# Start-up of the tensor engine: warm-up operand, PSUM placement of the rotary frequency column, and the point where the angle inputs are transposed

A Trainium2 kernel in raw Bass, reviewed for correctness before it was run.

## The reference

~~~python
import jax, jax.numpy as jnp
from jax import lax
import numpy as np
D_MODEL = 1024
BATCH = 1
SEQ = 256
DEPTH = 1
D_MIX = D_MODEL
GLA_HEADS = 4
GLA_HEAD_V = (D_MIX // 2) // GLA_HEADS
GLA_HEAD_K = GLA_HEAD_V // 2
GLA_GATE_RANK = 16
GLA_GATE_TAU = 16.0
GLA_CHUNK = 64
MOBA_HEADS = 4
MOBA_HEAD_DIM = (D_MIX - GLA_HEADS * GLA_HEAD_V) // MOBA_HEADS
MOBA_BLOCK = 256
MOBA_TOPK = 3
MOBA_QUERY_GROUP = 8
ROPE_THETA = 10000.0
D_FF = -(-8 * D_MODEL // (3 * 256)) * 256
EPS = 1e-6
GLA_QK = GLA_HEADS * GLA_HEAD_K
GLA_V = GLA_HEADS * GLA_HEAD_V
MOBA_W = MOBA_HEADS * MOBA_HEAD_DIM
IN_SIZES = (GLA_QK, GLA_QK, GLA_V, GLA_V, GLA_GATE_RANK, MOBA_W, MOBA_W, MOBA_W)
IN_OFFSETS = tuple(int(o) for o in np.cumsum((0,) + IN_SIZES))
D_IN_PROJ = IN_OFFSETS[-1]
kernel_name = "hymba_gla_moba_hybrid_block"
def rms_norm(x, gain):
    xf = x.astype(jnp.float32)
    y = xf * lax.rsqrt(jnp.mean(xf * xf, axis=-1, keepdims=True) + EPS)
    return (y * gain.astype(jnp.float32)).astype(x.dtype)
def rotary(x, positions):
    half = x.shape[-1] // 2
    inv_freq = jnp.power(ROPE_THETA, -jnp.arange(half, dtype=jnp.float32) / half)
    ang = positions.astype(jnp.float32)[:, :, None] * inv_freq
    cos = jnp.cos(ang)[:, None]
    sin = jnp.sin(ang)[:, None]
    xf = x.astype(jnp.float32)
    x1, x2 = xf[..., :half], xf[..., half:]
    return jnp.concatenate([x1 * cos - x2 * sin, x2 * cos + x1 * sin], axis=-1).astype(x.dtype)
def gla_chunked(q, k, v, log_a):
    B, H, S, dk = q.shape
    dv = v.shape[-1]
    nc = S // GLA_CHUNK
    rs = lambda t: t.reshape(B, H, nc, GLA_CHUNK, t.shape[-1])
    q = rs(q) * (dk ** -0.5)
    k = rs(k)
    v = rs(v)
    b = jnp.cumsum(rs(log_a), axis=3)
    b_last = b[:, :, :, -1:, :]
    q_dec = q * jnp.exp(b)
    k_inv = k * jnp.exp(-b)
    causal = jnp.tril(jnp.ones((GLA_CHUNK, GLA_CHUNK), dtype=bool))
    a = jnp.where(causal, jnp.einsum('bhncd,bhnsd->bhncs', q_dec, k_inv), 0.0)
    o_intra = jnp.einsum('bhncs,bhnsv->bhncv', a, v)
    k_to_end = k * jnp.exp(b_last - b)
    u = jnp.einsum('bhncd,bhncv->bhndv', k_to_end, v)
    chunk_decay = jnp.exp(b_last[:, :, :, 0, :])
    def step(state, inp):
        d, u_c = inp
        return d[..., None] * state + u_c, state
    _, s_prev = lax.scan(step, jnp.zeros((B, H, dk, dv), jnp.float32),
                         (jnp.moveaxis(chunk_decay, 2, 0), jnp.moveaxis(u, 2, 0)))
    s_prev = jnp.moveaxis(s_prev, 0, 2)
    o_inter = jnp.einsum('bhncd,bhndv->bhncv', q_dec, s_prev)
    return (o_intra + o_inter).reshape(B, H, S, dv)
def moba_attention(q, k, v):
    B, H, S, dh = q.shape
    nb = -(-S // MOBA_BLOCK)
    s_pad = nb * MOBA_BLOCK
    pad = ((0, 0), (0, 0), (0, s_pad - S), (0, 0))
    q_p, k_p, v_p = jnp.pad(q, pad), jnp.pad(k, pad), jnp.pad(v, pad)
    kb = k_p.reshape(B, H, nb, MOBA_BLOCK, dh)
    vb = v_p.reshape(B, H, nb, MOBA_BLOCK, dh)
    k_mean = jnp.mean(kb.astype(jnp.float32), axis=3)
    gate = jnp.einsum('bhsd,bhnd->bhsn', q_p.astype(jnp.float32), k_mean)
    q_blk = jnp.arange(s_pad) // MOBA_BLOCK
    past = jnp.arange(nb)[None, :] < q_blk[:, None]
    gate = jnp.where(past, gate, -jnp.inf)
    top = min(MOBA_TOPK, nb)
    _, sel = lax.top_k(gate, top)
    sel_valid = sel < q_blk[None, None, :, None]
    scale = dh ** -0.5
    bi = jnp.arange(B)[:, None, None, None]
    hi = jnp.arange(H)[None, :, None, None]
    G = MOBA_QUERY_GROUP
    def group(gi):
        start = gi * G
        qg = lax.dynamic_slice_in_dim(q_p, start, G, axis=2)
        selg = lax.dynamic_slice_in_dim(sel, start, G, axis=2)
        validg = lax.dynamic_slice_in_dim(sel_valid, start, G, axis=2)
        k_sel = kb[bi, hi, selg]
        v_sel = vb[bi, hi, selg]
        s_sel = jnp.einsum('bhgd,bhgnkd->bhgnk', qg, k_sel).astype(jnp.float32) * scale
        s_sel = jnp.where(validg[..., None], s_sel, -jnp.inf).reshape(B, H, G, top * MOBA_BLOCK)
        own = start // MOBA_BLOCK
        k_own = lax.dynamic_slice_in_dim(k_p, own * MOBA_BLOCK, MOBA_BLOCK, axis=2)
        v_own = lax.dynamic_slice_in_dim(v_p, own * MOBA_BLOCK, MOBA_BLOCK, axis=2)
        s_own = jnp.einsum('bhgd,bhkd->bhgk', qg, k_own).astype(jnp.float32) * scale
        qpos = start + jnp.arange(G)
        kpos = own * MOBA_BLOCK + jnp.arange(MOBA_BLOCK)
        s_own = jnp.where(kpos[None, :] <= qpos[:, None], s_own, -jnp.inf)
        p = jax.nn.softmax(jnp.concatenate([s_sel, s_own], axis=-1), axis=-1)
        p_sel = p[..., :top * MOBA_BLOCK].reshape(B, H, G, top, MOBA_BLOCK).astype(v.dtype)
        p_own = p[..., top * MOBA_BLOCK:].astype(v.dtype)
        return (jnp.einsum('bhgnk,bhgnkd->bhgd', p_sel, v_sel)
                + jnp.einsum('bhgk,bhkd->bhgd', p_own, v_own))
    out = lax.map(group, jnp.arange(s_pad // G))
    out = jnp.transpose(out, (1, 2, 0, 3, 4)).reshape(B, H, s_pad, dh)
    return out[:, :, :S]
def setup_inputs(seed: int = 0) -> dict:
    key = jax.random.key(seed)
    ks = jax.random.split(key, 16)
    f32 = jnp.float32
    nrm = lambda k, shape, fan: jax.random.normal(k, shape, f32) * (fan ** -0.5)
    gain = lambda k, shape: 1.0 + 0.02 * jax.random.normal(k, shape, f32)
    x = jax.random.normal(ks[0], (BATCH, SEQ, D_MODEL), f32)
    offsets = jax.random.randint(ks[1], (BATCH, 1), 0, 1024, dtype=jnp.int32)
    positions = (offsets + jnp.arange(SEQ, dtype=jnp.int32)[None, :]).astype(jnp.int32)
    return {
        "x": x,
        "positions": positions,
        "norm1_gain": gain(ks[2], (DEPTH, D_MODEL)),
        "w_in": nrm(ks[3], (DEPTH, D_MODEL, D_IN_PROJ), D_MODEL),
        "w_gate_up": nrm(ks[4], (DEPTH, GLA_GATE_RANK, GLA_QK), GLA_GATE_RANK),
        "b_gate": 0.1 * jax.random.normal(ks[5], (DEPTH, GLA_QK), f32),
        "gla_out_gain": gain(ks[6], (DEPTH, GLA_HEAD_V)),
        "moba_out_gain": gain(ks[7], (DEPTH, MOBA_HEAD_DIM)),
        "w_out": nrm(ks[8], (DEPTH, D_MIX, D_MODEL), D_MIX),
        "norm2_gain": gain(ks[9], (DEPTH, D_MODEL)),
        "w_ffn_gate": nrm(ks[10], (DEPTH, D_MODEL, D_FF), D_MODEL),
        "w_ffn_up": nrm(ks[11], (DEPTH, D_MODEL, D_FF), D_MODEL),
        "w_ffn_down": nrm(ks[12], (DEPTH, D_FF, D_MODEL), D_FF),
        "final_norm_gain": gain(ks[13], (D_MODEL,)),
    }
def reference(x, positions, norm1_gain, w_in, w_gate_up, b_gate, gla_out_gain, moba_out_gain,
              w_out, norm2_gain, w_ffn_gate, w_ffn_up, w_ffn_down, final_norm_gain):
    B, S, _ = x.shape
    dt = x.dtype
    to_heads = lambda t, h: t.reshape(B, S, h, -1).transpose(0, 2, 1, 3)
    for l in range(DEPTH):
        h = rms_norm(x, norm1_gain[l])
        proj = h @ w_in[l]
        parts = [proj[..., IN_OFFSETS[i]:IN_OFFSETS[i + 1]] for i in range(len(IN_SIZES))]
        gq, gk, gv, gr, g_low, mq, mk, mv = parts
        gate_logit = (g_low @ w_gate_up[l] + b_gate[l]).astype(jnp.float32)
        log_a = jax.nn.log_sigmoid(gate_logit) / GLA_GATE_TAU
        o_gla = gla_chunked(to_heads(gq, GLA_HEADS).astype(jnp.float32),
                            to_heads(gk, GLA_HEADS).astype(jnp.float32),
                            to_heads(gv, GLA_HEADS).astype(jnp.float32),
                            to_heads(log_a, GLA_HEADS)).astype(dt)
        o_gla = rms_norm(o_gla.transpose(0, 2, 1, 3), gla_out_gain[l])
        o_gla = (o_gla * jax.nn.silu(gr.reshape(B, S, GLA_HEADS, GLA_HEAD_V))).reshape(B, S, GLA_V)
        q_m = rotary(to_heads(mq, MOBA_HEADS), positions)
        k_m = rotary(to_heads(mk, MOBA_HEADS), positions)
        o_moba = moba_attention(q_m, k_m, to_heads(mv, MOBA_HEADS))
        o_moba = rms_norm(o_moba.transpose(0, 2, 1, 3), moba_out_gain[l]).reshape(B, S, MOBA_W)
        x = x + jnp.concatenate([o_gla, o_moba], axis=-1) @ w_out[l]
        h = rms_norm(x, norm2_gain[l])
        x = x + (jax.nn.silu(h @ w_ffn_gate[l]) * (h @ w_ffn_up[l])) @ w_ffn_down[l]
    return rms_norm(x, final_norm_gain)
_drawn_inputs = setup_inputs
def setup_inputs(seed=0):
    import zlib
    import numpy as np
    out = dict(_drawn_inputs(seed))
    spreads = {}
    factors = {'b_gate': 3.565,
     'gla_out_gain': 7.518,
     'moba_out_gain': 4.533,
     'norm2_gain': 4.757,
     'final_norm_gain': 2.75}
    for name, (base, spread) in spreads.items():
        noise = np.random.default_rng([zlib.crc32(name.encode()), seed]).standard_normal(out[name].shape)
        drawn = base * np.exp(spread * noise) if base else spread * noise
        out[name] = __import__('jax').numpy.asarray(drawn.astype(out[name].dtype))
    for name, factor in factors.items():
        out[name] = (out[name] * factor).astype(out[name].dtype)
    return out
~~~

## The kernel before

This version passed the check below.

Parts that the change does not touch are left out, as marked.

~~~python
from contextlib import ExitStack
import numpy as np
import concourse.bass as bass
from concourse import mybir
P = 128
SEQ, D = 256, 1024
T = SEQ // P
KC = D // P
HEADS = 4
DV = 128
DK = 64
PAIRS = HEADS // 2
MID = P // 2
RANK = 16
TAU = 16.0
QK = HEADS * DK
W = HEADS * DV
HALF = DV // 2
D_FF = 2816
EPS = 1e-6
ROPE_THETA = 10000.0
GQK, GV, GR, LOW, MQ, MK, MV = np.cumsum([0, 2 * QK, W, W, RANK, W, W]).tolist()
BLOCKS = (GQK, MQ, MK, MV, GV, GR)
FF = 256
PHASES = D_FF // FF
UNIT = 2048
RAW, RING = 3, 6
IN_UNITS, OUT_UNITS = 2 * len(BLOCKS), 4
EARLY = 2
PHASE0 = IN_UNITS + OUT_UNITS
UNITS = PHASE0 + 3 * PHASES
LOOPED = (PHASES - 3) // 2
LOW_COPIES = [P, KC, P // (2 * RANK), RANK]
SCALE = float(DV) ** -0.5
GATE_UP_BANKS = ((0, 3), (2, 1))
SQUARE = 32
QUADS = P // SQUARE
TURNED, MOVED = (0, 1), (2, 3)
GLA_TILES = 4 * PAIRS + PAIRS
MOBA_TILES = T * HEADS
X2T_BANKS = (3, 2)
X3_PARTS = ((0, 0, 512), (0, 512, 1024), (1, 0, 512), (1, 512, 768), (1, 768, 1024))
LAST_BANKS = (2, 0)
ROOT_D = float(D) ** -0.5
OUT1_DVE = ((0, 384), (384, 704))
OUT1_ACT = (704, 1024)
MASKED = -3.0e38
PI_BELOW = float(np.nextafter(np.float32(np.pi), np.float32(0)))
MAGIC = 1.5 * 2.0 ** 23
NORM1_ROW, NORM2_ROW, GLA_ROW, MOBA_ROW, GAIN_ROWS = 0, KC, 2 * KC, 2 * KC + 1, 2 * KC + 2
TWO_PI_BITS, TWO_PI_SCALE = 0x6487ED5110B4611A62633145C, 96
# ... lines 52 to 63 left out
def build_block(nc, x, positions, norm1_gain, w_in, w_gate_up, b_gate, gla_out_gain, moba_out_gain,
                w_out, norm2_gain, w_ffn_gate, w_ffn_up, w_ffn_down, final_norm_gain, inv_freq, out):
    f32, f32r, i32 = mybir.dt.float32, mybir.dt.float32r, mybir.dt.int32
    ALU = mybir.AluOpType
    ACT = mybir.ActivationFunctionType
    AX = mybir.AxisListType
    with ExitStack() as ctx:
        def sb(name, shape, dt=f32):
            return ctx.enter_context(nc.sbuf_tensor(name, [P, *shape], dt))
        def sem(name):
            return ctx.enter_context(nc.semaphore(name))
        acc = ctx.enter_context(nc.psum_tensor("acc", [P, 4, 512], f32))
        aux = ctx.enter_context(nc.psum_tensor("aux", [P, 4, 512], f32))
        raw = sb("raw", [RAW, UNIT])
        w_hi = sb("w_hi", [RING, UNIT], f32r)
        w_lo = sb("w_lo", [RING, UNIT], f32r)
        x_sb = sb("x_sb", [T, D])
        aT_hi = sb("aT_hi", [KC, SEQ], f32r)
        aT_lo = sb("aT_lo", [KC, SEQ], f32r)
        pT_hi = sb("pT_hi", [2, SEQ], f32r)
        pT_lo = sb("pT_lo", [2, SEQ], f32r)
        ident = sb("ident", [P])
        tri_mid = sb("tri_mid", [P], f32r)
        tri_cum = sb("tri_cum", [P], f32r)
# ... lines 88 to 96 left out
        pos_f = sb("pos_f", [T])
        cos_t = sb("cos_t", [T, HALF])
        sin_t = sb("sin_t", [T, HALF])
        ss = sb("ss", [2, T])
        ss_f = sb("ss_f", [len(X3_PARTS)])
# ... lines 102 to 107 left out
        rstd_h = sb("rstd_h", [2, 2 * HEADS])
        lowT = sb("lowT", [SEQ])
        glaT = sb("glaT", [GLA_TILES, P])
        state = sb("state", [HEADS, DV])
        row_max = sb("row_max", [2 * HEADS])
        neg_max = sb("neg_max", [2 * HEADS])
        row_sum = sb("row_sum", [2 * HEADS])
        gv = sb("gv", [T, W])
        mv = sb("mv", [T, W])
        reuse_a = sb("reuse_a", [1024])
        reuse_b = sb("reuse_b", [1024])
        reuse_c = sb("reuse_c", [1536])
        reuse_d = sb("reuse_d", [1024])
        reuse_e = sb("reuse_e", [2048])
        reuse_f = sb("reuse_f", [2048])
        gate_bias = mv[:, 0, W - QK:W]
        rot_tmp = mv[:, :, 0:HEADS * HALF].rearrange("p t (h d) -> p t h d", h=HEADS)
        low_w = w_hi[:, RING - 1, 0:KC * P].rearrange("p (k r w n) -> p k r w n", k=KC, w=2, n=RANK)
        turns_hi = w_lo[:, RING - 2, 0:P]
        pos_i = reuse_c[0:T, 0:P].bitcast(i32)
        pos_rows = reuse_c[0:T, P:2 * P]
        freq_row = reuse_c[0:1, 2 * P:2 * P + HALF]
        freq_col = reuse_c[0:HALF, 3 * P:3 * P + 1]
        freq = acc[:, 3, P:P + HALF]
        warm = w_lo[:, RING - 1, 0:SEQ]
        gain_rows = reuse_d[:, 0:P]
        other_rows = reuse_d[:, P:2 * P]
        gain_f = reuse_a[:, :]
        gqk = reuse_a[:, :].rearrange("p (t n) -> p t n", t=T)
        o_gla = reuse_a[:, :].rearrange("p (t h v) -> p t h v", t=T, h=HEADS)
        soft = reuse_b[:, 0:512].rearrange("p (t n) -> p t n", t=T)
        log_a = reuse_b[:, 512:1024].rearrange("p (t n) -> p t n", t=T)
        log_hi = pT_hi[:, :, :].rearrange("p k s -> p (k s)")
        log_lo = pT_lo[:, :, :].rearrange("p k s -> p (k s)")
        a_gla = reuse_b[:, :].rearrange("p (t h s) -> p t h s", t=T, h=HEADS)
        q_mid, k_mid = (reuse_c[:, 512 * i:512 * i + 512].rearrange("p (t n) -> p t n", t=T) for i in range(2))
        q_cum, k_end = (reuse_c[:, 1024 + QK * i:1024 + QK * (i + 1)] for i in range(2))
        gla_rows = reuse_c[:, 0:GLA_TILES * P].rearrange("p (n c i) -> p c n i", c=QUADS, i=SQUARE)
        gla_squares = reuse_f[:, 0:GLA_TILES * P].rearrange("p (c n i) -> p c n i", c=QUADS, i=SQUARE)
        squares = reuse_c[:, 0:1024]
        silu_g = reuse_c[:, 0:512].rearrange("p (t n) -> p t n", t=T)
        hiddenT = reuse_c[:, 1024:1536]
        hidden = reuse_c[:, 512:1024].rearrange("p (t n) -> p t n", t=T)
        out_sb = reuse_e[:, :].rearrange("p (t n) -> p t n", t=T)
        gla_headsT = reuse_b[:, :].rearrange("p (t h s) -> p t h s", t=T, h=HEADS)
        head_squares_sb = reuse_c[:, 0:1024].rearrange("p (t c h i) -> p t c h i", t=T, c=QUADS, i=SQUARE)
        m_raw = reuse_d[:, :].rearrange("p (t h d) -> p t h d", t=T, h=HEADS)
        o_moba = m_raw
        m_flat = reuse_d[:, :].rearrange("p (t n) -> p t n", t=T)
        m_rot = reuse_e[:, :].rearrange("p (w t h d) -> p w t h d", w=2, t=T, h=HEADS)
        s_0 = reuse_e[:, 0:512].rearrange("p (h k) -> p h k", h=HEADS)
        s_1 = reuse_e[:, 512:1536].rearrange("p (h k) -> p h k", h=HEADS)
        m_columns = reuse_a[:, :].rearrange("p (c n i) -> p c n i", c=QUADS, i=SQUARE)
        mT_q = reuse_f[:, 0:1024].rearrange("p (t h s) -> p t h s", t=T, h=HEADS)
        mT_k = reuse_f[:, 1024:2048].rearrange("p (h s) -> p h s", h=HEADS)
        m_rows = reuse_e[:, 0:1024].rearrange("p (n c i) -> p c n i", c=QUADS, i=SQUARE)
        m_squares = reuse_c[:, 0:1024].rearrange("p (c n i) -> p c n i", c=QUADS, i=SQUARE)
        probT = reuse_f[:, 0:1536].rearrange("p (b h q) -> p b h q", b=3, h=HEADS)
        silu_r = reuse_f[:, 0:1024].rearrange("p (t h v) -> p t h v", t=T, h=HEADS)
        x2T_left = reuse_b[:, :].rearrange("p (t k s) -> p t k s", t=T, k=4)
        x2_squares = reuse_d[:, :].rearrange("p (t c k i) -> p t c k i", t=T, c=QUADS, i=SQUARE)
        ang, turns, turns_lo, sin_arg = (reuse_e[:, n * T * HALF:(n + 1) * T * HALF] for n in range(4))
        x_loaded = [sem(f"x_loaded_{t}") for t in range(T)]
        rows_loaded = sem("rows_loaded")
        norm1_loaded = sem("norm1_loaded")
        low_loaded = sem("low_loaded")
        bias_loaded = sem("bias_loaded")
        first_loaded = [sem(f"first_loaded_{n}") for n in range(4 * EARLY)]
        warm_built = sem("warm_built")
        row0_hi_ready = sem("row0_hi_ready")
        up_zeroed = sem("up_zeroed")
        up_loaded = sem("up_loaded")
        pos_loaded = sem("pos_loaded")
        freq_loaded = sem("freq_loaded")
        pos_cast = sem("pos_cast")
        pos_in_psum = sem("pos_in_psum")
        pos_ready = sem("pos_ready")
        freq_in_psum = sem("freq_in_psum")
        freq_ready = sem("freq_ready")
        gain_f_loaded = sem("gain_f_loaded")
        raw_loaded = [sem(f"raw_loaded_{s}") for s in range(RAW)]
        out_stored = sem("out_stored")
        consts_built = sem("consts_built")
        ident_built = sem("ident_built")
        pool_seq = sem("pool_seq")
        act_seq = sem("act_seq")
        dve_seq = sem("dve_seq")
        gains_in_psum = sem("gains_in_psum")
        gains_ready = sem("gains_ready")
        xT_in_psum = sem("xT_in_psum")
        xT_hi_ready = sem("xT_hi_ready")
# ... lines 199 to 282 left out
        m_moves = nc.dram_tensor("m_moves", (P, QUADS, MOBA_TILES * SQUARE), f32).ap()
        block = ctx.enter_context(nc.Block())
        @block.sync
        def _(sp):
# ... lines 287 to 322 left out
            for n in range(2):
                sp.dma_start(w_up[n * RANK:(n + 1) * RANK, :], w_gate_up[0]).then_inc(up_loaded, 16)
            sp.dma_start(gate_bias, b_gate.to_broadcast([P, QK])).then_inc(bias_loaded, 16)
            def in_units(lo, hi):
                for u in range(lo, hi):
# ... lines 328 to 354 left out
            sp.wait_ge(x2_ready, 2 * T)
            sp.dma_start(gain_f, final_norm_gain.unsqueeze(0).to_broadcast([P, D])).then_inc(gain_f_loaded, 16)
            with sp.Fori(0, LOOPED) as i:
                for a in range(2):
# ... lines 359 to 368 left out
        def _(pool):
            n_seq = [0]
            def then(ins):
                n_seq[0] += 1
                ins.then_inc(pool_seq, 1)
                pool.wait_ge(pool_seq, n_seq[0])
            then(nc.gpsimd.memset(ident[:, :], 0.0))
            nc.gpsimd.affine_select(out=ident[:, :], in_=ident[:, :], compare_op=ALU.not_equal, fill=1.0, base=0,
                                    pattern=[[-1, P]], channel_multiplier=1).then_inc(ident_built, 1)
            nc.gpsimd.memset(w_up[:, :], 0.0).then_inc(up_zeroed, 1)
# ... lines 379 to 407 left out
            pool.wait_ge(low_hi_ready, 1)
            nc.gpsimd.tensor_tensor(low_w[:, :, :, 1, :], low_raw[:, :, :].unsqueeze(2).to_broadcast(LOW_COPIES),
                                    low_w[:, :, :, 0, :].bitcast(f32), ALU.subtract).then_inc(low_lo_ready, 1)
            for t in range(T):
# ... lines 412 to 427 left out
                if hi == D:
                    nc.gpsimd.tensor_tensor(rstd[:, 2, t:t + 1], ms_f[:, n:n + 1], minus_half[:, 0:1],
                                            ALU.pow).then_inc(rstd_ready, 1)
            pool.wait_ge(ms_ready, 1)
            nc.gpsimd.tensor_tensor(rstd[:, 2, 1:2], ms_f[:, 4:5], minus_half[:, 0:1], ALU.pow).then_inc(rstd_ready, 1)
        @block.tensor
        def _(pe):
            def product(dst, k, t, right_hi, right_lo, first, last, left_hi=aT_hi, left_lo=aT_lo):
                tok = slice(t * P, (t + 1) * P)
                nc.tensor.matmul(dst, left_hi[:, k, tok], right_hi, start=first, stop=False)
                nc.tensor.matmul(dst, left_hi[:, k, tok], right_lo, start=False, stop=False)
                return nc.tensor.matmul(dst, left_lo[:, k, tok], right_hi, start=False, stop=last)
            def unit_ready(u):
                pe.wait_ge(hi_ready, u - EARLY + 1)
                pe.wait_ge(lo_ready, u - EARLY + 1)
            def weights(slot, width, k, lo=0, hi=None):
                hi = width if hi is None else hi
                return (w_hi[:, slot, k * width + lo:k * width + hi], w_lo[:, slot, k * width + lo:k * width + hi])
            def warm_up(n):
                for _ in range(n):
                    nc.tensor.matmul(acc[:, 2, 0:SEQ], warm[:, 0:P], warm, start=True, stop=True)
            pe.wait_ge(warm_built, 1)
            warm_up(14)
            pe.wait_ge(ident_built, 1)
            def x_transposed(t, banks):
                for bank in banks:
                    for k in (2 * bank, 2 * bank + 1):
                        last = nc.tensor.transpose(aux[:, bank, (k % 2) * SEQ + t * P:(k % 2) * SEQ + (t + 1) * P],
                                                   x_sb[:, t, k * P:(k + 1) * P], ident[:, :])
                    if t == T - 1:
                        last.then_inc(xT_in_psum, 1)
            pe.wait_ge(x_loaded[0], 16)
            x_transposed(0, range(4))
            pe.wait_ge(norm1_loaded, 16)
            nc.tensor.transpose(acc[:, 3, NORM1_ROW:NORM1_ROW + KC], gain_rows[0:KC, :],
                                ident[0:KC, 0:KC]).then_inc(gains_in_psum, 1)
            pe.wait_ge(freq_loaded, 16)
            nc.tensor.transpose(acc[0:HALF, 0, 0:1], freq_row, ident[0:1, 0:1]).then_inc(freq_in_psum, 1)
            warm_up(2)
            pe.wait_ge(x_loaded[1], 16)
            x_transposed(1, range(4))
            pe.wait_ge(gains_ready, 1)
            pe.wait_ge(freq_ready, 1)
            nc.tensor.transpose(freq, freq_col.to_broadcast([HALF, P]), ident[0:HALF, 0:HALF]).then_inc(freq_in_psum, 1)
            pe.wait_ge(pos_cast, 1)
            nc.tensor.transpose(acc[:, 3, KC:KC + T], pos_rows, ident[0:T, 0:T]).then_inc(pos_in_psum, 1)
            def first_row(k):
                right_hi, right_lo = weights(k // 4, 512, k % 4)
                toks = [slice(t * P, (t + 1) * P) for t in range(T)]
                pe.wait_ge(xT_hi_ready, k + 1)
                pe.wait_ge(first_hi_ready, k) if k else pe.wait_ge(row0_hi_ready, 1)
                for t in range(T):
                    nc.tensor.matmul(acc[:, t, :], aT_hi[:, k, toks[t]], right_hi, start=k == 0, stop=False)
                pe.wait_ge(first_lo_ready, k + 1)
                for t in range(T):
                    nc.tensor.matmul(acc[:, t, :], aT_hi[:, k, toks[t]], right_lo, start=False, stop=False)
                pe.wait_ge(xT_lo_ready, k + 1)
                for t in range(T):
                    last = nc.tensor.matmul(acc[:, t, :], aT_lo[:, k, toks[t]], right_hi, start=False, stop=k == KC - 1)
                    if k == KC - 1 and t == 0:
                        last.then_inc(tile0_in_psum, 1)
                if k % 4 == 3:
                    last.then_inc(unit_used, 1)
            def other_gains():
                pe.wait_ge(gains_ready, 1)
                pe.wait_ge(rows_loaded, 48)
                nc.tensor.transpose(aux[:, 3, 0:GAIN_ROWS - KC], other_rows[0:GAIN_ROWS - KC, :],
                                    ident[0:GAIN_ROWS - KC, 0:GAIN_ROWS - KC]).then_inc(gains_in_psum, 1)
            def gate_low():
                pe.wait_ge(low_hi_ready, 1)
# ... lines 498 to 500 left out
                for k in range(KC):
                    left = w_hi[:, RING - 1, k * P:(k + 1) * P]
                    nc.tensor.matmul(aux[:, 2, 0:SEQ], left, aT_hi[:, k, :], start=k == 0, stop=False)
                    last = nc.tensor.matmul(aux[:, 2, 0:SEQ], left, aT_lo[:, k, :], start=False, stop=k == KC - 1)
                last.then_inc(low_in_psum, 1)
            def in_unit(u, midway=()):
# ... lines 507 to 510 left out
                for t in range(T):
                    for k in range(4):
                        last = product(acc[:, 2 * (b % 2) + t, :], 4 * h + k, t, *weights(u % RING, 512, k),
                                       h == 0 and k == 0, h == 1 and k == 3)
                    if h == 1 and t == 0:
# ... lines 516 to 520 left out
            def transposes(bank, blocks):
                for n, src in enumerate(blocks):
                    last = nc.tensor.transpose(aux[:, bank, n * P:(n + 1) * P], src, ident[:, :])
                return last
            def logits():
                pe.wait_ge(lowT_ready, 1)
                pe.wait_ge(up_loaded, 32)
                for t in range(T):
                    last = nc.tensor.matmul(aux[:, 1, t * QK:(t + 1) * QK], lowT[:, t * P:(t + 1) * P], w_up[:, :], start=True, stop=True)
                last.then_inc(logits_in_psum, 1)
            def cumulate():
                pe.wait_ge(log_a_ready, 1)
                pe.wait_ge(consts_built, 1)
                nc.tensor.matmul(aux[:, 2, :], tri_mid[:, :], log_hi, start=True, stop=False)
                nc.tensor.matmul(aux[:, 2, :], tri_mid[:, :], log_lo, start=False, stop=True)
                for t, tri in enumerate((tri_rest, tri_cum)):
                    cols, dst = slice(t * QK, (t + 1) * QK), slice((1 - t) * QK, (2 - t) * QK)
                    nc.tensor.matmul(aux[:, 3, dst], tri[:, :], log_hi[:, cols], start=True, stop=False)
                    last = nc.tensor.matmul(aux[:, 3, dst], tri[:, :], log_lo[:, cols], start=False, stop=True)
                last.then_inc(cum_in_psum, 1)
            def moba_k_transposed():
# ... lines 542 to 545 left out
            def gla_scores():
                pe.wait_ge(glaT_ready, 1)
                for t in range(T):
                    for pair in range(PAIRS):
                        col = (t * PAIRS + pair) * P
                        for par in range(2):
                            rows = slice(par * DK, (par + 1) * DK)
                            n = t * PAIRS + pair
                            last = nc.tensor.matmul(aux[:, 1 + par, col:col + P], glaT[rows, 2 * PAIRS + n, :],
                                                    glaT[rows, n, :], start=True, stop=True)
                last.then_inc(a_in_psum, 1)
            def moba_scores():
# ... lines 558 to 561 left out
                for h in range(HEADS):
                    last = nc.tensor.matmul(aux[:, 1, h * P:(h + 1) * P], mT_q[:, 0, h, :], mT_k[:, h, 0:P],
                                            start=True, stop=True)
                last.then_inc(scores_in_psum, 1)
                for h in range(HEADS):
                    last = nc.tensor.matmul(aux[:, 2 + h // 2, (h % 2) * SEQ:(h % 2 + 1) * SEQ], mT_q[:, 1, h, :],
                                            mT_k[:, h, :], start=True, stop=True)
                    if h % 2:
# ... lines 570 to 574 left out
            def moba_outputs():
# ... lines 576 to 578 left out
                for t, bank in ((0, 3), (1, 0)):
                    for h in range(HEADS):
                        for k in range(t + 1):
                            last = nc.tensor.matmul(aux[:, bank, h * DV:(h + 1) * DV], probT[:, t + k, h, :],
                                                    mv[:, k, h * DV:(h + 1) * DV], start=k == 0, stop=k == t)
                    last.then_inc(moba_in_psum, 1)
            def gla_updates():
                pe.wait_ge(block_ready, 10)
                pe.wait_ge(gla_ops_ready, 4)
                for pair in range(PAIRS):
                    for par in range(2):
                        h, rows = 2 * pair + par, slice(par * DK, (par + 1) * DK)
                        cols = slice(h * DV, (h + 1) * DV)
                        last = nc.tensor.matmul(aux[rows, 1, cols], k_end[:, h * DK:(h + 1) * DK], gv[:, 0, cols],
                                                start=True, stop=True)
                last.then_inc(update_in_psum, 1)
            def gla_outputs():
                pe.wait_ge(a_ready, 2)
                pe.wait_ge(states_ready, 2)
                for t in range(T):
                    for h in range(HEADS):
                        cols = slice(h * DV, (h + 1) * DV)
                        last = nc.tensor.matmul(aux[:, 1 + t, cols], a_gla[:, t, h, :], gv[:, t, cols],
                                                start=True, stop=t == 0)
                        if t:
                            last = nc.tensor.matmul(aux[:, 1 + t, cols], glaT[:, 4 * PAIRS + h // 2, :], state[:, h, :],
                                                    start=False, stop=True)
                    last.then_inc(gla_in_psum, 1)
# ... lines 607 to 612 left out
            def out_product(t, group, n):
                for k in range(4):
                    u = IN_UNITS + 2 * group + k // 2
                    last = product(acc[:, 2 * t + n, :], group * HEADS + k, t,
                                   *weights(u % RING, D, k % 2, 512 * n, 512 * n + 512),
                                   group == 0 and k == 0, group == 1 and k == 3)
                    if t == 1 and n == 1 and k % 2:
# ... lines 620 to 637 left out
            def down_part(slot, t, lo_col, hi_col, first=False, last=False, ks=(0, 1), stop=False):
                left = (aT_hi, aT_lo) if last else (pT_hi, pT_lo)
                n = lo_col // 512
                for k in ks:
                    ins = product(acc[:, 2 * t + n, lo_col - 512 * n:hi_col - 512 * n], k, t,
                                  *weights(slot, D, k, lo_col, hi_col), first and k == 0, (last or stop) and k == 1, *left)
                return ins
            def hiddenT_ready(j):
                pe.wait_ge(hiddenT_hi_ready, j)
                pe.wait_ge(hiddenT_lo_ready, j)
            def down(slot, j, first=False):
                hiddenT_ready(j)
                for t in range(T):
                    for n in range(2):
                        last = down_part(slot, t, 512 * n, 512 * n + 512, first)
                last.then_inc(unit_used, 1)
            def gate_up_phase(u, slot, parity):
                for h in range(2):
                    unit_ready(u + h)
                    for t in range(T):
                        gate_up((slot + h) % RING, h, t, parity)
            def ffn_phase(j, u, slot, parity, first=False):
                gate_up_phase(u, slot, parity)
                unit_ready(u + 2)
                down((slot + 2) % RING, j, first=first)
            midway = {2: [logits], 7: [moba_k_transposed], 8: [moba_scores],
                      9: [probs_transposed], 10: [moba_outputs, gla_updates], 11: [gla_outputs, lambda: heads_transposed(0, (3, 0))]}
            after = {3: [cumulate], 7: [gla_scores]}
            for k in range(KC):
                first_row(k)
            gate_low()
            other_gains()
            for u in range(EARLY, IN_UNITS):
                in_unit(u, midway.get(u, ()))
                for step in after.get(u, ()):
                    step()
            for t in range(T):
                pe.wait_ge(headsT_hi_ready, t + 1)
                pe.wait_ge(headsT_lo_ready, t + 1)
                pe.wait_ge(block_ready, 10) if t == 0 else pe.wait_ge(silu_r_ready, 2)
                for n in range(2):
                    if t == 0 and n == 0:
                        unit_ready(IN_UNITS + 1)
                    out_product(t, 0, n)
            unit_ready(IN_UNITS + 3)
            for t in range(T):
                pe.wait_ge(headsT_hi_ready, 2 + t + 1)
                pe.wait_ge(headsT_lo_ready, 2 + t + 1)
                for n in range(2):
                    out_product(t, 1, n)
                    if t == 1 and n == 0:
                        x2_right_transposed(0)
            for t in range(T):
                for h in range(2):
                    unit_ready(PHASE0 + h)
                    pe.wait_ge(x2T_hi_ready, t * KC + h * 4 + 4)
                    pe.wait_ge(x2T_lo_ready, t * KC + h * 4 + 4)
                    gate_up((PHASE0 + h) % RING, h, t, 0)
                if t == 0:
                    x2_right_transposed(1)
# ... lines 698 to 702 left out
            gate_up_phase(u, u, j % 2)
            before, final = (u + 2) % RING, (UNITS - 1) % RING
            unit_ready(u + 2)
            hiddenT_ready(j)
# ... lines 707 to 722 left out
        def _(act):
# ... lines 724 to 728 left out
            act.dma_start(gain_rows[0:KC, :], norm1_gain.rearrange("l (k p) -> (l k) p", p=P)).then_inc(norm1_loaded, 16)
            act.dma_start(freq_row, inv_freq).then_inc(freq_loaded, 16)
            act.dma_start(pos_i, positions.rearrange("b (t p) -> (b t) p", p=P)).then_inc(pos_loaded, 16)
            nc.scalar.preload_act_table(ACT.Exp)
            def split_as(slot, fills, used=None):
                act.wait_ge(raw_loaded[slot % RAW], fills * 32)
                if used is not None:
                    act.wait_ge(unit_used, used)
                nc.scalar.copy(w_hi[:, slot % RING, :], raw[:, slot % RAW, :]).then_inc(hi_ready, 1)
            def split(u):
                split_as(u, fill(u), u - RING + 1 if u >= RING else None)
            def sum_squares(norm, t):
                nc.scalar.activation(reuse_f[:, t * D:(t + 1) * D], x_sb[:, t, :], ACT.Square,
                                     accum_out=ss[:, norm, t:t + 1]).then_inc(ss_ready, 1)
            def take_block(b, dst):
                for t in range(T):
# ... lines 745 to 748 left out
                    act.wait_ge(rstd_ready, t + 1)
                    nc.scalar.activation(dst[:, t], acc[:, 2 * (b % 2) + t, :], ACT.Copy,
                                         scale=rstd[:, 0, t:t + 1]).then_inc(block_ready, 1)
            def take_xT(chunks):
                for k in chunks:
                    act.wait_ge(xT_in_psum, k // 2 + 1)
                    nc.scalar.mul(aT_hi[:, k, :], aux[:, k // 2, (k % 2) * SEQ:(k % 2 + 1) * SEQ],
                                  gains[:, NORM1_ROW + k:NORM1_ROW + k + 1]).then_inc(xT_hi_ready, 1)
            def split_first(n):
                act.wait_ge(first_loaded[n], 16)
                cols = slice((n % 4) * 512, (n % 4 + 1) * 512)
                nc.scalar.copy(w_hi[:, n // 4, cols], raw[:, n // 4, cols]).then_inc(first_hi_ready, 1)
            act.wait_ge(gains_ready, 1)
            take_xT((0, 1))
            for n in range(1, KC):
# ... lines 764 to 766 left out
            act.wait_ge(low_loaded, 16)
            nc.scalar.copy(low_w[:, :, :, 0, :], low_raw[:, :, :].unsqueeze(2).to_broadcast(LOW_COPIES)).then_inc(low_hi_ready, 1)
            split(2)
            for t in range(T):
# ... lines 771 to 845 left out
            def take_r(t):
                nc.scalar.activation(silu_r[:, t, :, :], acc[:, 2 + t, :].rearrange("p (h v) -> p h v", h=HEADS), ACT.Silu,
                                     scale=rstd[:, 0, t:t + 1]).then_inc(silu_r_ready, 1)
            act.wait_ge(tile0_in_psum, len(BLOCKS))
# ... lines 850 to 917 left out
            def ffn_phase(j, u, fills, slot, parity, n_units=3):
# ... lines 919 to 921 left out
                for n in range(n_units):
                    split_as(slot + 3 + n, fills + (1 if (slot + n) % RAW >= EARLY else 0), u + (n + 4 - RING))
                take_gate(j, u, parity)
            ffn_phase(1, phase_unit(1), fill(phase_unit(2) + 1), phase_unit(1), 1)
# ... lines 926 to 949 left out
            act.wait_ge(out1_right_ready, 1)
            act.dma_start(out[0, P:SEQ, lo:hi], out_sb[:, 1, lo:hi]).then_inc(out_stored, 16)
        @block.vector
        def _(dve):
# ... lines 954 to 958 left out
            def split(u, slot=None):
                slot = u if slot is None else slot
                dve.wait_ge(hi_ready, u - EARLY + 1)
                nc.vector.tensor_tensor(w_lo[:, slot % RING, :], raw[:, slot % RAW, :],
                                        w_hi[:, slot % RING, :].bitcast(f32), ALU.subtract).then_inc(lo_ready, 1)
            def lo_of_scaled(out_lo, src, gain, hi):
                return nc.vector.scalar_tensor_tensor(out=out_lo, in0=src, scalar=gain, in1=hi.bitcast(f32),
                                                      op0=ALU.mult, op1=ALU.subtract)
            def take_xT(chunks):
                for k in chunks:
                    dve.wait_ge(xT_hi_ready, k // 2 * 2 + 2)
                    lo_of_scaled(aT_lo[:, k, :], aux[:, k // 2, (k % 2) * SEQ:(k % 2 + 1) * SEQ],
                                 gains[:, NORM1_ROW + k:NORM1_ROW + k + 1], aT_hi[:, k, :]).then_inc(xT_lo_ready, 1)
            def split_first(n):
                slot, cols = n // 4, slice((n % 4) * 512, (n % 4 + 1) * 512)
                if n:
                    dve.wait_ge(first_hi_ready, n)
                else:
                    dve.wait_ge(first_loaded[0], 16)
                    nc.vector.tensor_copy(w_hi[:, 0, cols], raw[:, 0, cols]).then_inc(row0_hi_ready, 1)
                    dve.wait_ge(row0_hi_ready, 1)
                nc.vector.tensor_tensor(w_lo[:, slot, cols], raw[:, slot, cols], w_hi[:, slot, cols].bitcast(f32),
                                        ALU.subtract).then_inc(first_lo_ready, 1)
            nc.vector.memset(warm.bitcast(f32), 0.0).then_inc(warm_built, 1)
            dve.wait_ge(gains_in_psum, 1)
            nc.vector.tensor_copy(gains[:, 0:KC], acc[:, 3, 0:KC]).then_inc(gains_ready, 1)
            dve.wait_ge(gains_ready, 1)
            dve.wait_ge(freq_in_psum, 1)
            nc.vector.tensor_copy(freq_col, acc[0:HALF, 0, 0:1]).then_inc(freq_ready, 1)
            dve.wait_ge(pos_loaded, 16)
            nc.vector.tensor_copy(pos_rows, pos_i).then_inc(pos_cast, 1)
            split_first(0)
            take_xT((0,))
            for n in range(1, KC):
                take_xT((n,))
                split_first(n)
            def nearest_turns():
                then(nc.vector.tensor_scalar(turns, ang, 1.0 / (2.0 * np.pi), MAGIC, ALU.mult, ALU.add))
                then(nc.vector.tensor_scalar(turns, turns, -MAGIC, None, ALU.add))
            def take_off(n, part):
                then(nc.vector.scalar_tensor_tensor(out=ang, in0=n, scalar=-part, in1=ang, op0=ALU.mult, op1=ALU.add))
            dve.wait_ge(pos_in_psum, 1)
            nc.vector.tensor_copy(pos_f[:, :], acc[:, 3, KC:KC + T]).then_inc(pos_ready, 1)
            dve.wait_ge(freq_in_psum, 2)
            dve.wait_ge(pos_ready, 1)
            for t in range(T):
                last = nc.vector.tensor_scalar(ang[:, t * HALF:(t + 1) * HALF], freq[:, :], pos_f[:, t:t + 1], None, ALU.mult)
            then(last)
            nearest_turns()
            then(nc.vector.tensor_copy(turns_hi, turns))
            then(nc.vector.tensor_tensor(turns_lo, turns, turns_hi.bitcast(f32), ALU.subtract))
            split(2)
# ... lines 1011 to 1013 left out
            dve.wait_ge(low_in_psum, 1)
            nc.vector.tensor_copy(lowT[:, :], aux[:, 2, 0:SEQ]).then_inc(lowT_ready, 1)
            dve.wait_ge(gains_in_psum, 2)
            nc.vector.tensor_copy(gains[:, KC:GAIN_ROWS], aux[:, 3, 0:GAIN_ROWS - KC]).then_inc(gains_ready, 1)
            take_off(turns_hi.bitcast(f32), two_pi_parts(5)[2])
            take_off(turns_lo, two_pi_parts(5)[2])
# ... lines 1020 to 1041 left out
            def rotate(which):
                dve.wait_ge(block_ready, 4 + 2 * which)
                dve.wait_ge(sin_ready, 1)
                cos, sin = (v[:, :, :].unsqueeze(2).to_broadcast([P, T, HEADS, HALF]) for v in (cos_t, sin_t))
                a, b = m_raw[:, :, :, 0:HALF], m_raw[:, :, :, HALF:DV]
                out_a, out_b = m_rot[:, which, :, :, 0:HALF], m_rot[:, which, :, :, HALF:DV]
                nc.vector.tensor_tensor(out_a, a, cos, ALU.mult)
                nc.vector.tensor_tensor(out_b, b, cos, ALU.mult)
# ... lines 1050 to 1074 left out
            dve.wait_ge(consts_built, 1)
            mask = gla_mask[:, :].bitcast(i32).unsqueeze(1).to_broadcast([P, PAIRS, P])
            for t, bank in ((0, 1), (1, 2)):
                dve.wait_ge(a_in_psum, 1)
# ... lines 1079 to 1084 left out
            then(nc.vector.tensor_tensor(s_0, aux[:, 1, :].rearrange("p (h k) -> p h k", h=HEADS),
                                         causal[:, P:2 * P].unsqueeze(1).to_broadcast([P, HEADS, P]), ALU.add))
            then(nc.vector.reduce_max(row_max[:, 0:HEADS], s_0, AX.X))
            nc.vector.tensor_scalar(neg_max[:, 0:HEADS], row_max[:, 0:HEADS], -SCALE, None, ALU.mult).then_inc(max_ready, 1)
            for n in range(2):
                dve.wait_ge(scores_in_psum, n + 2)
                last = nc.vector.tensor_tensor(s_1[:, 2 * n:2 * n + 2, :], aux[:, 2 + n, :].rearrange("p (h k) -> p h k", h=2),
                                               causal[:, :].unsqueeze(1).to_broadcast([P, 2, 2 * P]), ALU.add)
            then(last)
            then(nc.vector.reduce_max(row_max[:, HEADS:2 * HEADS], s_1, AX.X))
# ... lines 1095 to 1106 left out
            def normed(group, t, bank, dst):
                factor = rstd_h[:, group, t * HEADS:(t + 1) * HEADS].unsqueeze(2).to_broadcast([P, HEADS, DV])
                return nc.vector.tensor_tensor(dst, aux[:, bank, :].rearrange("p (h v) -> p h v", h=HEADS), factor, ALU.mult)
            dve.wait_ge(probs_ready, 2)
# ... lines 1111 to 1160 left out
            def residual(t, n, ready):
                cols = slice(512 * n, 512 * n + 512)
                nc.vector.tensor_tensor(x_sb[:, t, cols], acc[:, 2 * t + n, :], x_sb[:, t, cols], ALU.add).then_inc(ready, 1)
            def take_x2T(t, k, src):
                tok = slice(t * P, (t + 1) * P)
# ... lines 1166 to 1275 left out
_INS = ["x", "positions", "norm1_gain", "w_in", "w_gate_up", "b_gate", "gla_out_gain", "moba_out_gain", "w_out",
        "norm2_gain", "w_ffn_gate", "w_ffn_up", "w_ffn_down", "final_norm_gain"]
def kernel(**inputs):
# ... lines 1279 to 1285 left out
    args = [nc.dram_tensor(f"in_{name}", a.shape, _mybir.dt.from_np(a.dtype), kind="ExternalInput").ap()
            for name, a in arrays.items()]
    out = nc.dram_tensor("out", (1, SEQ, D), _mybir.dt.float32, kind="ExternalOutput").ap()
# ... lines 1289 to 1292 left out
~~~

## The change

The change shortens the path to the first projection matmuls. Warm-up multiplies a built-in bf16 constant, so the tensor engine no longer waits for a Vector memset, and all sixteen warm-up matmuls run before the first transpose. The position and frequency transposes for the rotary angles move behind the first row of the input projection. The frequency column is now staged in PSUM bank 3 of `acc`. Vector casts the positions first, while it would otherwise wait for the gains.

~~~diff
--- before.py
+++ after.py
@@ -128,9 +128,9 @@
         pos_rows = reuse_c[0:T, P:2 * P]
         freq_row = reuse_c[0:1, 2 * P:2 * P + HALF]
         freq_col = reuse_c[0:HALF, 3 * P:3 * P + 1]
         freq = acc[:, 3, P:P + HALF]
-        warm = w_lo[:, RING - 1, 0:SEQ]
+        warm = nc.const_aps.tensor(1.0, (P, SEQ), mybir.dt.bfloat16)
         gain_rows = reuse_d[:, 0:P]
         other_rows = reuse_d[:, P:2 * P]
         gain_f = reuse_a[:, :]
         gqk = reuse_a[:, :].rearrange("p (t n) -> p t n", t=T)
@@ -172,9 +172,8 @@
         norm1_loaded = sem("norm1_loaded")
         low_loaded = sem("low_loaded")
         bias_loaded = sem("bias_loaded")
         first_loaded = [sem(f"first_loaded_{n}") for n in range(4 * EARLY)]
-        warm_built = sem("warm_built")
         row0_hi_ready = sem("row0_hi_ready")
         up_zeroed = sem("up_zeroed")
         up_loaded = sem("up_loaded")
         pos_loaded = sem("pos_loaded")
@@ -445,10 +444,9 @@
                 return (w_hi[:, slot, k * width + lo:k * width + hi], w_lo[:, slot, k * width + lo:k * width + hi])
             def warm_up(n):
                 for _ in range(n):
                     nc.tensor.matmul(acc[:, 2, 0:SEQ], warm[:, 0:P], warm, start=True, stop=True)
-            pe.wait_ge(warm_built, 1)
-            warm_up(14)
+            warm_up(16)
             pe.wait_ge(ident_built, 1)
             def x_transposed(t, banks):
                 for bank in banks:
                     for k in (2 * bank, 2 * bank + 1):
@@ -461,17 +459,17 @@
             pe.wait_ge(norm1_loaded, 16)
             nc.tensor.transpose(acc[:, 3, NORM1_ROW:NORM1_ROW + KC], gain_rows[0:KC, :],
                                 ident[0:KC, 0:KC]).then_inc(gains_in_psum, 1)
             pe.wait_ge(freq_loaded, 16)
-            nc.tensor.transpose(acc[0:HALF, 0, 0:1], freq_row, ident[0:1, 0:1]).then_inc(freq_in_psum, 1)
-            warm_up(2)
+            nc.tensor.transpose(acc[0:HALF, 3, KC + T:KC + T + 1], freq_row, ident[0:1, 0:1]).then_inc(freq_in_psum, 1)
             pe.wait_ge(x_loaded[1], 16)
             x_transposed(1, range(4))
-            pe.wait_ge(gains_ready, 1)
-            pe.wait_ge(freq_ready, 1)
-            nc.tensor.transpose(freq, freq_col.to_broadcast([HALF, P]), ident[0:HALF, 0:HALF]).then_inc(freq_in_psum, 1)
-            pe.wait_ge(pos_cast, 1)
-            nc.tensor.transpose(acc[:, 3, KC:KC + T], pos_rows, ident[0:T, 0:T]).then_inc(pos_in_psum, 1)
+            def angle_inputs():
+                pe.wait_ge(gains_ready, 1)
+                pe.wait_ge(pos_cast, 1)
+                nc.tensor.transpose(acc[:, 3, KC:KC + T], pos_rows, ident[0:T, 0:T]).then_inc(pos_in_psum, 1)
+                pe.wait_ge(freq_ready, 1)
+                nc.tensor.transpose(freq, freq_col.to_broadcast([HALF, P]), ident[0:HALF, 0:HALF]).then_inc(freq_in_psum, 1)
             def first_row(k):
                 right_hi, right_lo = weights(k // 4, 512, k % 4)
                 toks = [slice(t * P, (t + 1) * P) for t in range(T)]
                 pe.wait_ge(xT_hi_ready, k + 1)
@@ -664,8 +662,10 @@
                       9: [probs_transposed], 10: [moba_outputs, gla_updates], 11: [gla_outputs, lambda: heads_transposed(0, (3, 0))]}
             after = {3: [cumulate], 7: [gla_scores]}
             for k in range(KC):
                 first_row(k)
+                if k == 0:
+                    angle_inputs()
             gate_low()
             other_gains()
             for u in range(EARLY, IN_UNITS):
                 in_unit(u, midway.get(u, ()))
@@ -978,16 +978,15 @@
                     nc.vector.tensor_copy(w_hi[:, 0, cols], raw[:, 0, cols]).then_inc(row0_hi_ready, 1)
                     dve.wait_ge(row0_hi_ready, 1)
                 nc.vector.tensor_tensor(w_lo[:, slot, cols], raw[:, slot, cols], w_hi[:, slot, cols].bitcast(f32),
                                         ALU.subtract).then_inc(first_lo_ready, 1)
-            nc.vector.memset(warm.bitcast(f32), 0.0).then_inc(warm_built, 1)
+            dve.wait_ge(pos_loaded, 16)
+            nc.vector.tensor_copy(pos_rows, pos_i).then_inc(pos_cast, 1)
             dve.wait_ge(gains_in_psum, 1)
             nc.vector.tensor_copy(gains[:, 0:KC], acc[:, 3, 0:KC]).then_inc(gains_ready, 1)
             dve.wait_ge(gains_ready, 1)
             dve.wait_ge(freq_in_psum, 1)
-            nc.vector.tensor_copy(freq_col, acc[0:HALF, 0, 0:1]).then_inc(freq_ready, 1)
-            dve.wait_ge(pos_loaded, 16)
-            nc.vector.tensor_copy(pos_rows, pos_i).then_inc(pos_cast, 1)
+            nc.vector.tensor_copy(freq_col, acc[0:HALF, 3, KC + T:KC + T + 1]).then_inc(freq_ready, 1)
             split_first(0)
             take_xT((0,))
             for n in range(1, KC):
                 take_xT((n,))
~~~

## The check

The check is the build for the chip, then a run in the instruction-level simulator with its race detector on. The run must end, and the outputs must be finite and agree with the reference within bounds. The ways it can end:

A. it passes
B. a data race: two accesses to the same memory (SBUF, PSUM or DRAM) that nothing orders, a PSUM bank conflict among them
C. a semaphore race: a wait that different increments can meet, or an increment or clear that is not ordered with a wait and can change what the wait sees
D. deadlock or hang: instructions wait on each other for ever, whether the build finds the cycle, the simulator stops, or the run times out
E. NaN or inf turns up in an output or on the way
F. wrong values: finite, but they differ from the reference by more than the check allows
G. a read of memory that was never written or still holds another tile's data, or an access out of bounds
H. the build refuses the kernel: no space, an operand or instruction that the hardware rules do not allow, or a check of the builder such as low-precision accumulation
I. the chip stops the program with an error

## The review, before the run

**PSUM bank 3 of `acc`, start-up (least trust).** PE transposes the norm gains into `acc[:, 3, 0:KC]` and raises `gains_in_psum`. It then waits only for `freq_loaded`, a DMA semaphore, and writes `acc[0:HALF, 3, KC + T:KC + T + 1]`.

DVE, released by `dve.wait_ge(gains_in_psum, 1)`, reads `acc[:, 3, 0:KC]` to fill `gains`. PE's `pe.wait_ge(gains_ready, 1)` now sits in `angle_inputs`, far after the frequency write. Nothing orders that write with the gains read.

The columns are disjoint: 0–7 against 10. The bank is the same, and partitions 0–63 are shared. The Trainium skill's "PSUM — Partial Sum Buffer" page says two engines on one bank and quadrant collide even at different columns. The old code put this column in `acc[0:HALF, 0, 0:1]`, a different bank, so the overlap was harmless. `x_loaded[0]` is a large load awaited earlier, so the tiny frequency load has probably landed and the two transposes run back to back just as DVE wakes.

**The same bank, angle inputs.** Previously the frequency broadcast was written first and the positions last, so `pos_in_psum` covered both writes. Now positions go first and raise `pos_in_psum`, then PE writes `freq` in columns 128–191 of bank 3.

DVE waits `pos_in_psum` 1 and reads `acc[:, 3, KC:KC + T]`; it waits `freq_in_psum` 2 only afterwards. DVE's other waits in between are on `first_loaded[0]`, `first_hi_ready`, `row0_hi_ready` and `xT_hi_ready`, none of which depends on that PE write. In time the read comes after the eight-step split loop and is probably well clear, but no semaphore says so.

The rest of the kernel keeps engines apart by bank. `take_xT` on DVE waits `k // 2 * 2 + 2`, so ACT finishes both chunks of a bank before DVE reads it. `moba_outputs` and `gla_outputs` signal once per bank.

**Position write against the frequency copy.** PE writes positions before waiting `freq_ready`. However, `first_row(0)` has already waited `row0_hi_ready`, which DVE raises after the frequency copy in its in-order stream. Safe.

**Banks 0 and 1.** The frequency column no longer uses bank 0, so `first_row(0)` cannot overwrite it. The transposes inside `angle_inputs` touch bank 3 only and cannot clear the open accumulation groups' bits.

**Bank 3 reuse by the next block.** `in_unit(2)` needs `lo_ready` from `split(2)`, which DVE issues after `ang` has read `freq`. Safe.

**Warm-up.** It writes `acc[:, 2, 0:SEQ]`, which nobody reads before a `start=True` group overwrites it. Both operands are bf16 and the output is fp32. The stride-0 broadcast is legal for a read; `freq_col.to_broadcast` is already used so. What remains is whether the constant exists in bf16 and is initialised before the block; likely, but not shown.

**Removed memset and semaphore.** Visible uses of `warm_built` are all removed. The `w_lo` slot it zeroed is refilled by a split before use.

**Semaphore counts.** `freq_in_psum` reaches 2 and `pos_in_psum` 1, both from PE in order. `gains_in_psum` reaches 2 with `other_gains`. `pos_cast` and `freq_ready` each get one increment.

**Deadlock.** `first_row(0)` needs ACT's `xT_hi_ready`, and DVE's `row0_hi_ready`, `first_lo_ready` and `xT_lo_ready`. DVE gets there from `pos_loaded`, `gains_in_psum` and `freq_in_psum` 1, all met before `first_row`. DVE does not wait on `angle_inputs` until its split loop is finished. No cycle.

**SBUF.** `pos_i`, `pos_rows`, `freq_row` and `freq_col` are disjoint regions of `reuse_c`. Later owners of `reuse_c` in the visible code come after the angles.

**Numerics.** No computed value changes.

The open doubt is whether the detector judges PSUM by bank or by byte. By bank, the gains read against the frequency write is reported first.

A 0.27, B 0.63, C 0.01, D 0.02, E 0.01, F 0.01, G 0.02, H 0.02, I 0.01

Forecast: B.

## The result

The version failed with a data race.

~~~text
PsumBankConflict: PSUM bank conflict (core 0): DVE READ(acc) and the earlier PE WRITE(acc) both use PSUM bank 3, partitions 0-31, and nothing orders them: the earlier instruction is PE instruction #26 and engine DVE is only synchronized with PE instructions through #25. Two engines may not access one 2048-byte PSUM bank within the same 32-partition quadrant at the same time, reads included and whether or not their bytes overlap (here partitions 0-63 on PE and 0-127 on DVE): the bank is one single-ported RAM per partition and the hardware does not arbitrate. On trn2 the NEFF runs to completion and NRT reports TRAINIUM_NC_ERROR_TYPE_PSUM_COLLISION (NRT_EXEC_COMPLETED_WITH_ERR, code 1004), a colliding read can return corrupted data and a colliding Activation or DVE write is mostly dropped; measured for every pairing of a PE write, an Activation read or write and a DVE read or write in one block, clean across quadrants and across banks. Order the two with a semaphore wait, or put them on different banks. (neuron-cc's scheduler fences such pairs, in a pass concourse does not run; Tile serializes the accesses to each PSUM bank.)
Prior Instruction I-338 :  PE Matmult wait:S[freq_loaded]>=16 out=[dt.float32@acc_set+1546:[[2048, 64], [1, 1]]] in=[dt.float32@ident_set:[[128, 1], [1, 1]], dt.float32@reuse_c_set+256:[[1536, 1], [1, 64]]] start_tensor_calc=True stop_tensor_calc=True is_transpose=True tile_size=(32, 64) tile_position=(0, 0)  update:S[freq_in_psum]++1
Current Instruction I-1796 : DVE TensorCopy wait:S[gains_in_psum]>=1 out=[dt.float32@gains_set:[[18, 128], [1, 8]]] in=[dt.float32@acc_set+1536:[[2048, 128], [1, 8]]]  update:S[gains_ready]++1
~~~

## The repair

A later version passed the same check. Against the failing version:

~~~diff
--- before.py
+++ after.py
@@ -454,27 +454,27 @@
                                                    x_sb[:, t, k * P:(k + 1) * P], ident[:, :])
                     if t == T - 1:
                         last.then_inc(xT_in_psum, 1)
             pe.wait_ge(x_loaded[0], 16)
             x_transposed(0, range(4))
             pe.wait_ge(norm1_loaded, 16)
             nc.tensor.transpose(acc[:, 3, NORM1_ROW:NORM1_ROW + KC], gain_rows[0:KC, :],
                                 ident[0:KC, 0:KC]).then_inc(gains_in_psum, 1)
             pe.wait_ge(freq_loaded, 16)
-            nc.tensor.transpose(acc[0:HALF, 3, KC + T:KC + T + 1], freq_row, ident[0:1, 0:1]).then_inc(freq_in_psum, 1)
+            nc.tensor.transpose(acc[0:HALF, 0, 0:1], freq_row, ident[0:1, 0:1]).then_inc(freq_in_psum, 1)
             pe.wait_ge(x_loaded[1], 16)
             x_transposed(1, range(4))
             def angle_inputs():
-                pe.wait_ge(gains_ready, 1)
                 pe.wait_ge(pos_cast, 1)
                 nc.tensor.transpose(acc[:, 3, KC:KC + T], pos_rows, ident[0:T, 0:T]).then_inc(pos_in_psum, 1)
-                pe.wait_ge(freq_ready, 1)
                 nc.tensor.transpose(freq, freq_col.to_broadcast([HALF, P]), ident[0:HALF, 0:HALF]).then_inc(freq_in_psum, 1)
+            pe.wait_ge(gains_ready, 1)
+            pe.wait_ge(freq_ready, 1)
             def first_row(k):
                 right_hi, right_lo = weights(k // 4, 512, k % 4)
                 toks = [slice(t * P, (t + 1) * P) for t in range(T)]
                 pe.wait_ge(xT_hi_ready, k + 1)
                 pe.wait_ge(first_hi_ready, k) if k else pe.wait_ge(row0_hi_ready, 1)
                 for t in range(T):
                     nc.tensor.matmul(acc[:, t, :], aT_hi[:, k, toks[t]], right_hi, start=k == 0, stop=False)
                 pe.wait_ge(first_lo_ready, k + 1)
                 for t in range(T):
@@ -979,32 +979,32 @@
                     dve.wait_ge(row0_hi_ready, 1)
                 nc.vector.tensor_tensor(w_lo[:, slot, cols], raw[:, slot, cols], w_hi[:, slot, cols].bitcast(f32),
                                         ALU.subtract).then_inc(first_lo_ready, 1)
             dve.wait_ge(pos_loaded, 16)
             nc.vector.tensor_copy(pos_rows, pos_i).then_inc(pos_cast, 1)
             dve.wait_ge(gains_in_psum, 1)
             nc.vector.tensor_copy(gains[:, 0:KC], acc[:, 3, 0:KC]).then_inc(gains_ready, 1)
             dve.wait_ge(gains_ready, 1)
             dve.wait_ge(freq_in_psum, 1)
-            nc.vector.tensor_copy(freq_col, acc[0:HALF, 3, KC + T:KC + T + 1]).then_inc(freq_ready, 1)
+            nc.vector.tensor_copy(freq_col, acc[0:HALF, 0, 0:1]).then_inc(freq_ready, 1)
             split_first(0)
             take_xT((0,))
             for n in range(1, KC):
                 take_xT((n,))
                 split_first(n)
             def nearest_turns():
                 then(nc.vector.tensor_scalar(turns, ang, 1.0 / (2.0 * np.pi), MAGIC, ALU.mult, ALU.add))
                 then(nc.vector.tensor_scalar(turns, turns, -MAGIC, None, ALU.add))
             def take_off(n, part):
                 then(nc.vector.scalar_tensor_tensor(out=ang, in0=n, scalar=-part, in1=ang, op0=ALU.mult, op1=ALU.add))
             dve.wait_ge(pos_in_psum, 1)
+            dve.wait_ge(freq_in_psum, 2)
             nc.vector.tensor_copy(pos_f[:, :], acc[:, 3, KC:KC + T]).then_inc(pos_ready, 1)
-            dve.wait_ge(freq_in_psum, 2)
             dve.wait_ge(pos_ready, 1)
             for t in range(T):
                 last = nc.vector.tensor_scalar(ang[:, t * HALF:(t + 1) * HALF], freq[:, :], pos_f[:, t:t + 1], None, ALU.mult)
             then(last)
             nearest_turns()
             then(nc.vector.tensor_copy(turns_hi, turns))
             then(nc.vector.tensor_tensor(turns_lo, turns, turns_hi.bitcast(f32), ALU.subtract))
             split(2)
             for part in two_pi_parts(5)[:2]:
~~~

## Which parts matter

Each of these was run through the same check:

- the repair without its part at lines 467 to 472 (from `pe.wait_ge(gains_ready, 1)`) of the failing version: passed the check
- only the part of the repair at lines 463 to 463 (from `nc.tensor.transpose(acc[0:HALF, 3, KC + T:KC + T + 1], freq_row, ident`) of the failing version: read memory that it had not written, or went out of bounds ("RuntimeError: Attempt to read data for psum tensor acc (id: 1) accessed memory that's uninitialized")
- the repair without its part at lines 988 to 988 (from `nc.vector.tensor_copy(freq_col, acc[0:HALF, 3, KC + T:KC + T + 1]).the`) of the failing version: read memory that it had not written, or went out of bounds ("RuntimeError: Attempt to read data for psum tensor acc (id: 1) accessed memory that's uninitialized")
- only the part of the repair at lines 467 to 472 (from `pe.wait_ge(gains_ready, 1)`) of the failing version: failed with a data race, as before
- only the part of the repair at lines 988 to 988 (from `nc.vector.tensor_copy(freq_col, acc[0:HALF, 3, KC + T:KC + T + 1]).the`) of the failing version: failed with a data race, as before
- only the part of the repair at lines 1000 to 1001 (from `nc.vector.tensor_copy(pos_f[:, :], acc[:, 3, KC:KC + T]).then_inc(pos_`) of the failing version: failed with a data race, as before

## Why

**The fault.** In the failing version PE puts two small transposes into bank 3 of `acc`, one after the other. The first writes the norm gains to `acc[:, 3, NORM1_ROW:NORM1_ROW + KC]`, columns 0–7, and raises `gains_in_psum`. The second writes the frequency column to `acc[0:HALF, 3, KC + T:KC + T + 1]`, column 10 on partitions 0–63. Between them PE waits only with `pe.wait_ge(freq_loaded, 16)`, which a DMA satisfies.

DVE wakes on `dve.wait_ge(gains_in_psum, 1)` and reads `acc[:, 3, 0:KC]`. That wait covers PE up to the gains transpose and nothing later. PE's wait for `gains_ready` stands in `angle_inputs`, which is called after `first_row(0)`, so it does not hold back the frequency write.

The message agrees in each number. `acc_set+1546` is 3·512 + 10, and `acc_set+1536` is 3·512, so both lie in bank 3. Sixteen warm-up matmuls, eight transposes of `x_sb` for tile 0 and the gains transpose make 25 PE instructions. The frequency transpose is therefore #26, one past the point to which DVE is synchronised. The columns are disjoint, but the rule goes by bank and 32-partition quadrant.

In the version that passed, the frequency column was in `acc[0:HALF, 0, 0:1]`. PE waited for `gains_ready` before it wrote bank 3 again.

**What removes it.** Line 463 moves PE's write back to bank 0, and line 988 moves DVE's read with it. They are one change in two places. With only line 463, or with all but line 988, the run stops on an uninitialised read, because DVE and PE then name different banks. With only line 988 the race remains.

This cures the fault. The gains read and the frequency write no longer share a bank, so nothing has to order them. Bank 0 is also safe against `first_row(0)`: that waits for `row0_hi_ready`, which DVE raises after the frequency copy in its in-order stream.

**What is not needed.** Lines 467–472 move the waits for `gains_ready` and `freq_ready` to before `first_row`. The repair without this part passed, and this part alone still raced. The position write was already held back by the wait for `gains_ready` at the head of `angle_inputs`, and by `row0_hi_ready`, for which `first_row(0)` waits.

**Lines 1000–1001.** These put `dve.wait_ge(freq_in_psum, 2)` before the read of the positions. Alone they do not touch the reported race. They concern a second pair: `angle_inputs` writes positions first and raises `pos_in_psum`, then writes `freq` into the same bank 3. DVE, released by `pos_in_psum`, could read the positions during that second write. By reading, no semaphore orders this pair in the failing version.

No run shown isolates it. Both passing runs after the change contain these lines, and the failing runs stopped at the gains read or at an uninitialised read. The repair without them was not run, so whether it would be reported is not settled. The smallest set shown to pass is lines 463, 988 and 1000–1001.

Another cure for the reported pair, not run, would leave the column in bank 3 and put `pe.wait_ge(gains_ready, 1)` before the frequency transpose. It would leave the second pair as it is.

## On a chip

It could do harm on a chip. The Trainium skill's "PSUM — Partial Sum Buffer" page says that a TensorE write and a VectorE read at the same time in one bank and quadrant raise `PSUM_COLLISION`, end with status 1004 and mostly give the reader wrong data, which here would be the norm gains. Whether the two accesses would overlap in time on a given run is not shown.

## The review in hindsight

The review was right and named the reported pair as its least trusted place. The deciding step was to ask what orders DVE's gains read with the next PE write to the same bank: "PE's `pe.wait_ge(gains_ready, 1)` now sits in `angle_inputs`, far after the frequency write. Nothing orders that write with the gains read." It then judged by bank and quadrant, not by columns, and recalled that bank 0 had made the old overlap harmless.

One step carried no weight: the guess that "the tiny frequency load has probably landed and the two transposes run back to back". The conflict was reported for want of an order, as the message says, so load times need not be estimated.

The second pair it raised, positions read against the `freq` write, is real by reading and is closed in the repair. No run isolates it. Its argument that `row0_hi_ready` puts later PE writes after the frequency copy agrees with the run that left out the moved waits and passed: there that semaphore orders the bank 0 write of `first_row(0)` after the copy. The position write itself is not tested by that run, since the copy then reads bank 0.

## What to carry to other kernels

When a small result is moved to another PSUM bank, list every read and write of that bank by another engine in the same 32-partition quadrants, and find the wait that orders each pair. Disjoint columns do not help. When two writes to one bank change places, check that the semaphore the reader waits on still comes from the last of them. When a wait is moved later in an engine's stream, check each write of that engine that the wait used to precede.
